# A change to a kernel

A Trainium2 kernel in Tile for eight cores. Each change is traced through the code before it is run; then its result is given, and at the end why.

## The inputs

From the reference program:

~~~python
D_MODEL = 1024
BATCH = 1
SEQ = 1024
DEPTH = 2
N_MIXERS = 2
N_POOL_LAYERS = (DEPTH + 1) // 2
N_MLSTM_LAYERS = DEPTH // 2
POOL_WINDOWS = (2, 4, 8, 16)
N_POOL_GROUPS = len(POOL_WINDOWS)
POOL_GROUP_DIM = D_MODEL // N_POOL_GROUPS
N_HEADS = 4
DV = D_MODEL // N_HEADS
DQK = DV // 2
CHUNK = 64
QK_W = N_HEADS * DQK
V_W = N_HEADS * DV
MLSTM_IN_W = 2 * QK_W + 2 * V_W + 2 * N_HEADS
D_FF = int(math.ceil(8 * D_MODEL / 3 / 256) * 256)
EPS = 1e-6
kernel_name = "hybrid_pool_mlstm_swiglu_trunk"
_drawn_inputs = setup_float32
def setup_float32(seed: int = 0) -> dict:
    key = jax.random.key(0)
    ks = jax.random.split(key, 16)
    f32 = jnp.float32
    nrm = lambda k, shape, s: jax.random.normal(k, shape, f32) * s
    fgate_bias = jnp.linspace(3.0, 6.0, N_HEADS, dtype=f32)
    gate_bias = jnp.concatenate([
        nrm(ks[6], (N_MLSTM_LAYERS, N_HEADS), 0.1),
        fgate_bias[None, :] + nrm(ks[7], (N_MLSTM_LAYERS, N_HEADS), 0.1)], axis=-1)
    return {
        "x": nrm(ks[0], (BATCH, SEQ, D_MODEL), 1.0),
        "pool_norm": 1.0 + nrm(ks[1], (N_POOL_LAYERS, D_MODEL), 0.02),
        "pool_w": nrm(ks[2], (N_POOL_LAYERS, N_POOL_GROUPS, POOL_GROUP_DIM, POOL_GROUP_DIM), POOL_GROUP_DIM ** -0.5),
        "pool_scale": 0.5 + nrm(ks[3], (N_POOL_LAYERS, D_MODEL), 0.05),
        "mlstm_norm": 1.0 + nrm(ks[4], (N_MLSTM_LAYERS, D_MODEL), 0.02),
        "mlstm_w_in": nrm(ks[5], (N_MLSTM_LAYERS, D_MODEL, MLSTM_IN_W), D_MODEL ** -0.5),
        "mlstm_gate_bias": gate_bias,
        "mlstm_head_norm": 1.0 + nrm(ks[8], (N_MLSTM_LAYERS, V_W), 0.02),
        "mlstm_w_out": nrm(ks[9], (N_MLSTM_LAYERS, V_W, D_MODEL), V_W ** -0.5),
        "ffn_norm": 1.0 + nrm(ks[10], (DEPTH, D_MODEL), 0.02),
        "ffn_w_in": nrm(ks[11], (DEPTH, D_MODEL, 2 * D_FF), D_MODEL ** -0.5),
        "ffn_w_out": nrm(ks[12], (DEPTH, D_FF, D_MODEL), D_FF ** -0.5),
        "final_norm": 1.0 + nrm(ks[13], (D_MODEL,), 0.02),
    }
def setup_float32(seed=0):
    import zlib
    import numpy as np
    out = dict(_drawn_inputs(seed))
    spreads = {}
    factors = {'pool_norm': 4.416, 'mlstm_norm': 3.206, 'mlstm_head_norm': 6.903, 'final_norm': 2.741}
    for name, (base, spread) in spreads.items():
        noise = np.random.default_rng([zlib.crc32(name.encode()), seed]).standard_normal(out[name].shape)
        drawn = base * np.exp(spread * noise) if base else spread * noise
        out[name] = __import__('jax').numpy.asarray(drawn.astype(out[name].dtype))
    for name, factor in factors.items():
        out[name] = (out[name] * factor).astype(out[name].dtype)
    return out
def setup_inputs():
    return {k: jnp.asarray(v).astype(jnp.bfloat16) for k, v in setup_float32(0).items()}
~~~

## The kernel

This version passes the check below. Parts that the changes do not touch are left out, as marked.

~~~python
import numpy as np
import ml_dtypes
import concourse.bass as bass
from concourse import mybir
from concourse.libnrt import (
    PhysicalAddress,
    get_dma_mask_from_physical,
    logical_to_physical_core_id,
)
F32 = mybir.dt.float32
BF16 = mybir.dt.bfloat16
ACTF = mybir.ActivationFunctionType
# ... lines 13 to 15 left out
D = 1024
KB = 8
T = 256
DFF = 2816
FH = DFF // 2
NF = FH // 128
# ... lines 22 to 33 left out
def _band_tables():
    band = np.zeros((4, 128, 4, 144), np.float32)
    band1 = np.zeros((128, 4, 128), np.float32)
# ... lines 37 to 66 left out
def kernel(tc, ins, outs):
# ... lines 68 to 71 left out
    pr = pid // 2
# ... lines 73 to 80 left out
    band1_d = nc.inline_tensor(band1_np.astype(bft).reshape(128, 4 * 128), name="bandd")
# ... lines 82 to 86 left out
    with ExitStack() as es:
        es.enter_context(tc.manual_schedule(engines={mybir.EngineType.PE, mybir.EngineType.Activation, mybir.EngineType.DVE}))
        const = es.enter_context(tc.tile_pool(name="const", bufs=1))
        wpool = es.enter_context(tc.tile_pool(name="wts", bufs=1))
        act_p = es.enter_context(tc.tile_pool(name="acts", bufs=1))
        work = es.enter_context(tc.tile_pool(name="work", bufs=3))
        ps = es.enter_context(tc.tile_pool(name="psum", bufs=1, space=bass.MemoryType.PSUM))
        def bank(dt=F32):
            return ps.tile([128, 512 if dt == F32 else 1024], dt, name="bank", tag="bank", bufs=8)
        SYNC = mybir.DependencyInfo(mybir.DependencyClass.Sync, mybir.DependencyReason.DATA)
        x = ins["x"]
        identb = const.tile([128, 128], BF16, name="identb")
        xh = act_p.tile([16, D], BF16, name="xh", tag="vt")
        xb = act_p.tile([128, 2, D], BF16, name="xb", tag="og")
        band = act_p.tile([128, 4, 144], BF16, name="band", tag="gT")
        band1 = act_p.tile([128, 4, 128], BF16, name="band1", tag="kw")
# ... lines 103 to 126 stand in the diff
            depth = depth_now[0]
            inst = nc.sync.dma_start(dst, src)
            if len(loads) >= depth:
                tc.add_manual_dep(inst.ins, loads[-depth].ins.name, SYNC, reason="few loads in flight")
            loads.append(inst)
        w_in = ins["ffn_w_in"]
        w_out = ins["ffn_w_out"]
        wi = [[None] * 4 for _ in range(2)]
        wo = [[None] * 4 for _ in range(2)]
        def load_ffn(l, small_loads=None):
            for c, (b0, nb) in enumerate(CHUNKS):
                n = nb * 128
                tg = wpool.tile([128, KB, n], BF16, name=f"wg{l}{c}", tag=f"wg{c}")
                tu = wpool.tile([128, KB, n], BF16, name=f"wu{l}{c}", tag=f"wu{c}")
                for kh in range(2):
                    for t_, off in ((tg, 0), (tu, DFF)):
                        src = w_in[l, :, bass.ds(par * FH + (off + b0 * 128), n)].rearrange("(kb p) n -> p kb n", p=128)
# ... lines 144 to 147 left out
            for c, (b0, nb) in enumerate(CHUNKS):
                t_ = wpool.tile([128, nb, D], BF16, name=f"wo{l}{c}", tag=f"wo{c}")
# ... lines 150 to 154 left out
        wm = ins["mlstm_w_in"]
        wgt = wpool.tile([128, KB, 4], BF16, name="wgt")
        tabs = const.tile([128, 3, 128], F32, name="tabs")
        tri, maskbig, identf = tabs[:, 0, :], tabs[:, 1, :], tabs[:, 2, :]
        gb = const.tile([128, 4], BF16, name="gb")
        coef = const.tile([128, 16], F32, name="coef")
        gfin = const.tile([128, D], BF16, name="gfin")
        def cols(off, n):
            return wm[0, :, bass.ds(off, n)].rearrange("(kb p) n -> p kb n", p=128)
        def small_loads():
            nc.sync.dma_start(tabs[:], tab_d[:, :].rearrange("p (a t) -> p a t", a=3))
            nc.sync.dma_start(gb[:, 0:2], ins["mlstm_gate_bias"][0, bass.ds(par * 2, 2)].partition_broadcast(128))
# ... lines 167 to 173 stand in the diff
        wv, wog = wvo[:, :, 0:512], wvo[:, :, 512:1024]
        wmo = wpool.tile([128, 4, D], BF16, name="wmo")
        nc.sync.dma_start(wgt[:, :, 0:2], cols(par * 2 + 3072, 2))
        nc.sync.dma_start(wgt[:, :, 2:4], cols(par * 2 + 3076, 2))
        for kh in range(2):
            ks = slice(kh * 4, kh * 4 + 4)
# ... lines 180 to 182 left out
        for kh in range(2):
            ks = slice(kh * 4, kh * 4 + 4)
            wload(wog[:, ks], cols(par * 512 + 2048, 512)[:, ks])
        wmo_src = ins["mlstm_w_out"][0].rearrange("(b p) d -> p b d", p=128)
        for kh in range(2):
            wload(wmo[:, kh * 2 : kh * 2 + 2], wmo_src[:, kh * 2 : kh * 2 + 2])
        load_ffn(1)
        nc.sync.dma_start(gfin[:], ins["final_norm"][:].partition_broadcast(128))
        nc.scalar.preload_act_table_set(LNEXP)
        ones1 = const.tile([128, 128], BF16, name="ones1")
        nc.vector.memset(ones1[:], 1.0)
        wrm = const.tile([128, 512], BF16, name="wrm")
        nc.vector.memset(wrm[:], 0.0)
        ssq = const.tile([128, 4], F32, name="ssq")
        nc.vector.memset(ssq[:], 1.0)
        epsb = const.tile([128, 1], F32, name="epsb")
        nc.vector.memset(epsb[:], EPS)
        lneps = const.tile([128, 1], F32, name="lneps")
        nc.vector.memset(lneps[:], float(np.log(EPS)))
        ones_d = const.tile([128, 128], BF16, name="ones_d")
        nc.vector.memset(ones_d[:], 1.0 / D)
        ones_h = const.tile([128, 128], BF16, name="ones_h")
        nc.vector.memset(ones_h[:], 1.0 / 256)
        onesf = const.tile([128, 128], F32, name="onesf")
        nc.vector.memset(onesf[:], 1.0)
        zer = const.tile([128, 128], F32, name="zer")
        nc.vector.memset(zer[:], 0.0)
        def keep_warm(n):
# ... lines 211 to 217 stand in the diff
        rs = const.tile([128, 4], F32, name="rs")
        def ssq_split(src, np_, c):
            nc.scalar.activation(junk[0][0:np_, :], src[:, 0:512], ACTF.Square, accum_out=ssq[0:np_, c : c + 1])
            nc.vector.scalar_tensor_tensor(
                junk[1][0:np_, :], src[:, 512:D], 1.0, src[:, 512:D], op0=ALU.mult, op1=ALU.mult, accum_out=ssv[0:np_, c : c + 1]
            )
        def rstd_small(dst, src):
            nc.scalar.activation(dst, src, ACTF.Ln, scale=1.0 / D, bias=epsb[:])
            nc.scalar.activation(dst, dst, ACTF.Exp, scale=-0.5)
        def transposes(b):
            xp = bank(BF16)
# ... lines 229 to 277 stand in the diff
            nc.scalar.activation(sq, src, ACTF.Square)
            return sq
        def norm_mm(sqp, sqs, n0, n1):
            n = n1 - n0
            for jj in range(n):
                nc.tensor.matmul(sqp, lhsT=ones_d[:], rhs=sqs[:, jj, :], start=n0 + jj == 0, stop=n0 + jj == KB - 1)
        def rstd(sqp, n):
            rb = work.tile([128, n], F32, name="rb", tag=f"rb{n}", bufs=2)
            nc.scalar.activation(rb[:], sqp, ACTF.Ln, bias=epsb[:])
            nc.scalar.activation(rb[:], rb[:], ACTF.Exp, scale=-0.5)
            return rb
        def scale_h(xn, gv, rb, hs):
            for j in range(KB):
# ... lines 291 to 318 stand in the diff
                norm_mm(sqp[:, 0:128], r[dq], dq * 4, dq * 4 + 4)
            rb = rstd(sqp[:, 0:128], 128)
            scale_h(xn, gv, rb, HS[hf])
        xn0 = act_p.tile([128, KB, T], BF16, name="xn0", tag="xn")
        a0 = act_p.tile([128, NF, T], BF16, name="a0", tag="ffa")
        fblk = [(c, i) for c, (b0, nb) in enumerate(CHUNKS) for i in range(nb)]
        def ffn0_mm(gus, fs, hs, by_k):
            order = [(f, half, k) for f in fs for half in range(2) for k in range(KB)]
            if by_k:
                order = [(f, half, k) for k in range(KB) for f in fs for half in range(2)]
            n = hs.stop - hs.start
            for f, half, k in order:
                c, i = fblk[f]
                nc.tensor.matmul(
# ... lines 333 to 339 stand in the diff
        def ffn0_act(gu, f):
# ... lines 341 to 362 stand in the diff
        rcv = act_p.tile([128, 3, 520], BF16, name="rcv")
        scv = act_p.tile([128, 3, 4], F32, name="scv")
        def pair_send(cc, pieces):
            for arm in tc.SwitchCoreId([POOL], n=128):
                dst = arm.pa.phys ^ 1
                assert dst == logical_to_physical_core_id(arm.logical ^ 1, 0, trn_type="TRN2")
# ... lines 369 to 375 left out
        def quad_send(cc, src, dst, sem):
            for arm in tc.SwitchCoreId([POOL], n=128):
# ... lines 378 to 386 left out
                for k in range(3):
                    pa, _ = _bounce(arm.pa.phys, dsts[k])
                    transfers.append(
                        bass.RemoteDMATransfer(
                            dma_engine_mask=masks[k],
                            srcs=[src],
                            dsts=[bass.Dst(dst[:, k, :], rid=pa.rid, pnc=pa.pnc, write_sem=sem.sem)],
# ... lines 394 to 399 left out
        def out_half(mm, hf, hook1=None, hook2=None):
            hs = HS[hf]
            for dq in range(2):
                op = bank()
                for jj in range(4):
                    if dq == 1 and jj == 0 and hook1:
                        hook1()
                    if dq == 1 and jj == 2 and hook2:
                        hook2()
                    mm(dq * 4 + jj, op[:, jj * 128 : (jj + 1) * 128], hs)
                nc.scalar.copy(sb[:, hf, dq, :], op[:])
                hq = hT[:, dq * 4 : dq * 4 + 4, hs]
                nc.vector.tensor_tensor(hq, hq, op[:].rearrange("p (j t) -> p j t", j=4), op=ALU.add)
        def send_half(cc, rv, hf, sems):
            inc = pair_send(cc, [(rv[:, hf, dq, :], sb[:, hf, dq, :], sems[hf * 2 + dq]) for dq in range(2)])
            for dq in range(2):
                cc.wait_inc(sems[hf * 2 + dq], inc, acquire=[rv[:, hf, dq, :]])
        def recv_half(rv, hf):
            hs = HS[hf]
            r = []
            for dq in range(2):
                hq = hT[:, dq * 4 : dq * 4 + 4, hs]
                nc.vector.tensor_tensor(hq, hq, rv[:, hf, dq, :].rearrange("p (j t) -> p j t", j=4), op=ALU.add)
                r.append(square(hq, 4))
# ... lines 424 to 433 stand in the diff
            nc.scalar.preload_act_table_set(LNEXP)
            def mm_ffn0(j, o, hs):
                for c, (b0, nb) in enumerate(CHUNKS):
                    for i in range(nb):
                        f = b0 + i
                        nc.tensor.matmul(
                            o, lhsT=wo[0][c][:, i, j * 128 : (j + 1) * 128], rhs=a0[:, f, hs], start=f == 0, stop=f == NF - 1
                        )
            xm = act_p.tile([128, KB, T], BF16, name="xm", tag="xn")
            st = {}
            out_half(mm_ffn0, 0)
            send_half(cc, rv0, 0, cc.sems[0:4])
            out_half(
                mm_ffn0,
                1,
                lambda: st.update(r=recv_half(rv0, 0)),
                lambda: norm_half(st["r"], 0, xm, g_ml),
            )
            send_half(cc, rv0, 1, cc.sems[0:4])
# ... lines 453 to 458 left out
            qT = act_p.tile([128, 2, T], BF16, name="qT")
# ... lines 460 to 503 left out
            def proj_k(tb):
                o = proj_T(wk, 2, HS[tb])
                nc.vector.tensor_copy(kT[:, :, HS[tb]], o)
            def proj_q(tb):
                o = proj_T(wq, 2, HS[tb])
                nc.scalar.activation(qT[:, :, HS[tb]], o, ACTF.Copy, scale=float(128**-0.5))
            def gate_ln(tb):
                nc.scalar.activation(og[:, tb], og[:, tb], ACTF.Ln, bias=1.0)
                nc.scalar.activation(og[:, tb], og[:, tb], ACTF.Exp, scale=-1.0)
            def gate_hn(tb):
                for b in range(4):
                    nc.vector.tensor_scalar(og[:, tb, b, :], og[:, tb, b, :], hn[:, b : b + 1], None, op0=ALU.mult)
            def proj_o(tb):
                o = proj_T(wog, 4, HS[tb])
                nc.scalar.activation(og[:, tb], o, ACTF.Exp, scale=-1.0)
                gate_ln(tb)
                gate_hn(tb)
            gates_v(0)
            r1 = recv_half(rv0, 1)
            proj_k(0)
            cums(0)
# ... lines 525 to 530 stand in the diff
            cums(1)
            bcasts(1)
            sc = act_p.tile([128, 4], F32, name="sc")
            nc.vector.tensor_copy(sc[:, 2:4], Ml[:, :, T - 1])
            nc.vector.tensor_copy(sc[:, 0:2], Bb[:, :, T - 1])
            quad_send(cc, sc[:], scv[:], cc.sems[8])
            nam = work.tile([128, 2], F32, name="nam", bufs=1)
            nc.vector.tensor_scalar(nam[:], sc[:, 2:4], -1.0, None, op0=ALU.mult)
            wst = work.tile([128, 2, 2], F32, name="wst", bufs=1)
            for h in range(2):
                nc.scalar.activation(wst[:, :, h], atok[:, :, h], ACTF.Exp, bias=nam[:, h : h + 1])
            kw = act_p.tile([128, 2, 2, 128], BF16, name="kw", tag="kw")
            ktp = bank(BF16)
            for tb in range(2):
                for h in range(2):
                    i = tb * 2 + h
                    nc.tensor.transpose(ktp[:, i * 128 : (i + 1) * 128], kT[:, h, HS[tb]], identb[:])
            proj_q(1)
            op1 = proj_T(wog, 4, HS[1])
# ... lines 550 to 575 left out
            quad_send(cc, msg[:], rcv[:], cc.sems[9])
# ... lines 577 to 579 left out
            e4 = work.tile([128, 2, 4], F32, name="e4", bufs=1)
            pr4 = work.tile([128, 2, 4, 3], F32, name="pr4", bufs=1)
            nc.vector.tensor_tensor(
                pr4[:],
                coef[:, 0:12].rearrange("p (a b) -> p a b", a=4).unsqueeze(1).to_broadcast([128, 2, 4, 3]),
                btot.unsqueeze(2).to_broadcast([128, 2, 4, 3]),
                op=ALU.mult,
            )
            nc.vector.tensor_reduce(e4[:], pr4[:], axis=AX.X, op=ALU.add)
            nc.vector.tensor_tensor(e4[:, :, 0:3], e4[:, :, 0:3], amax, op=ALU.add)
            nc.vector.tensor_tensor(e4[:], e4[:], coef[:, 12:16].unsqueeze(1).to_broadcast([128, 2, 4]), op=ALU.add)
            mprev = work.tile([128, 2], F32, name="mprev", bufs=1)
            nc.vector.tensor_reduce(mprev[:], e4[:], axis=AX.X, op=ALU.max)
            nc.vector.tensor_tensor(e4[:], e4[:], mprev[:].unsqueeze(2).to_broadcast([128, 2, 4]), op=ALU.subtract)
            cf = work.tile([128, 2, 4], F32, name="cf", bufs=1)
            nc.scalar.activation(cf[:], e4[:], ACTF.Exp)
            dn = work.tile([128, 2, T], F32, name="dn", bufs=1)
            dp = work.tile([128, 2, T], F32, name="dp", bufs=1)
# ... lines 598 to 604 stand in the diff
            Ss = [bank(), bank()]
            def decay(hf):
                hs = HS[hf]
                for h in range(2):
                    nc.vector.tensor_scalar(dn[:, h, hs], Ml[:, h, hs], mprev[:, h : h + 1], 0.0, op0=ALU.subtract, op1=ALU.min)
                nc.scalar.activation(cM[:, :, hs], dn[:, :, hs], ACTF.Exp)
                for h in range(2):
                    nc.vector.tensor_scalar(dp[:, h, hs], Ml[:, h, hs], mprev[:, h : h + 1], 0.0, op0=ALU.subtract, op1=ALU.max)
                nc.scalar.activation(inter[:, :, hs], dp[:, :, hs], ACTF.Exp, scale=-1.0)
                nc.vector.tensor_tensor(qS[:, :, hs], qT[:, :, hs], cM[:, :, hs], op=ALU.mult)
                S = Ss[hf]
                nb = hf + 1
                for h in range(2):
# ... lines 618 to 624 stand in the diff
                else:
                    nc.vector.tensor_tensor(P0[:].rearrange("p h t -> p (h t)"), Ss[0][:, 0:256], A0[:].rearrange("p h t -> p (h t)"), op=ALU.mult)
            def emax(hf):
                hs = HS[hf]
# ... lines 629 to 644 stand in the diff
                for h in range(2):
                    ps_ = [P1[:, h, 0, :], P1[:, h, 1, :]] if hf else [P0[:, h, :]]
                    for dv in range(2):
                        o = num[:, (h * 2 + dv) * 128 : (h * 2 + dv + 1) * 128]
                        for tb, p_ in enumerate(ps_):
                            nc.tensor.matmul(
                                o, lhsT=vt[:, tb, h * 256 + dv * 128 : h * 256 + (dv + 1) * 128], rhs=p_, start=h + dv + tb == 0, stop=False, skip_group_check=True
                            )
# ... lines 653 to 671 stand in the diff
                sqn = work.tile([128, 512], BF16, name="sqn", tag="sq", bufs=4)
                nc.scalar.activation(sqn[:], num[:], ACTF.Square)
                d2 = work.tile([128, 256], F32, name="d2", tag="d2", bufs=2)
                nc.scalar.activation(d2[:], den[:, 0:256], ACTF.Square, scale=float(EPS**0.5))
                for h in range(2):
                    for dv in range(2):
                        i = h * 2 + dv
                        nc.tensor.matmul(
                            den[:, 256 + h * 128 : 384 + h * 128], lhsT=ones_h[:], rhs=sqn[:, i * 128 : (i + 1) * 128], start=dv == 0, stop=dv == 1, skip_group_check=True
                        )
                return d2
            nos = [work.tile([128, 512], F32, name=f"no{i}", tag=("no", "dn")[i], bufs=1) for i in range(2)]
            def post_b(hf, num, den, d2):
                dv2 = d2[:].rearrange("p (h t) -> p h t", h=2)
                nc.vector.tensor_tensor(dv2, dv2, em[:, :, HS[hf]], op=ALU.max)
                nc.vector.tensor_tensor(d2[:], d2[:], den[:, 256:512], op=ALU.add)
                nc.scalar.activation(d2[:], d2[:], ACTF.Ln)
                nc.scalar.activation(d2[:], d2[:], ACTF.Exp, scale=-0.5)
                nc.vector.tensor_tensor(nos[hf][:], num[:], og[:, hf].rearrange("p b t -> p (b t)"), op=ALU.mult)
            def post_c(hf, d2):
                nc.vector.tensor_tensor(
                    gT[:, :, HS[hf]].rearrange("p (h v) t -> p h v t", h=2),
                    nos[hf][:].rearrange("p (h v t) -> p h v t", h=2, v=2),
                    d2[:].rearrange("p (h t) -> p h t", h=2).unsqueeze(2).to_broadcast([128, 2, 2, 128]),
# ... lines 696 to 723 stand in the diff
                gu = bank()
                n = min(2, NF - f0)
                for k in range(KB):
                    for f in range(f0, f0 + n):
                        c, i = fblk[f]
                        for half in range(2):
                            o = gu[:, half * 256 + (f - f0) * 128 : half * 256 + (f - f0 + 1) * 128]
                            nc.tensor.matmul(
                                o,
                                lhsT=wi[1][c][half][:, k, i * 128 : (i + 1) * 128],
                                rhs=xn1[:, k, HS[tb]],
                                start=k == 0 and half == 0 and f == f0,
                                stop=k == KB - 1,
                                skip_group_check=True,
                            )
                return gu, n
            def in_act(tb, f0, gu, n):
                sg = work.tile([128, T], F32, name="sg", tag="sg", bufs=2)
                nc.scalar.activation(sg[:, 0 : n * 128], gu[:, 0 : n * 128], ACTF.Silu)
                v = lambda ap: ap.rearrange("p (a t) -> p a t", a=n)
                nc.vector.tensor_tensor(a1[:, f0 : f0 + n, HS[tb]], v(gu[:, 256 : 256 + n * 128]), v(sg[:, 0 : n * 128]), op=ALU.mult)
            g0 = in_mm(0, 0)
            gate_hn(1)
            post_b(1, *nd1, d21)
            post_c(1, d21)
# ... lines 749 to 760 stand in the diff
        def out_mm(tb, half):
            fo = bank()
            hs = slice(half * 512, (half + 1) * 512)
            for jj in range(4):
                nc.tensor.matmul(
                    fo[:, jj * 128 : (jj + 1) * 128], lhsT=hb[:, half * 4 + jj, HS[tb]], rhs=identb[:], start=jj == 0, stop=False, skip_group_check=True
                )
            for f, (c, i) in enumerate(fblk):
                nc.tensor.matmul(
                    fo[:], lhsT=a1[:, f, HS[tb]], rhs=wo[1][c][:, i, hs], start=False, stop=f == NF - 1, skip_group_check=True
                )
            nc.scalar.copy(fsb[:, tb, hs], fo[:])
            return fo
        def own(t_, p_, *idx):
            return t_[(slice(64 * p_, 64 * p_ + 64),) + idx]
        def fsend(cc, tb, sems):
            pieces = []
            for half in range(2):
                hs = slice(half * 512, (half + 1) * 512)
                pieces.append((lambda p_, hs=hs: own(frv, 1 - p_, tb, hs), lambda p_, hs=hs: own(fsb, 1 - p_, tb, hs), sems[half]))
            inc = pair_send(cc, pieces)
            for half in range(2):
                cc.wait_inc(sems[half], inc, acquire=[frv[:, tb, half * 512 : (half + 1) * 512]])
# ... lines 784 to 789 left out
        def fnorm(tb):
# ... lines 791 to 795 left out
            nc.scalar.activation(yo[:, 640:D], fin[tb][:, 640:D], ACTF.Copy, scale=fs)
            return yo
        def gather(cc, tb, yo, sems):
            for arm in tc.SwitchCoreId([POOL], n=512):
# ... lines 800 to 806 left out
                cc.remote_dma(
                    own(gat, r % 2, r // 2, tb, slice(0, D)), own(yo, r % 2, slice(0, D)), remote_sem=sems[r // 2], pid=pa.pnc, routing_id=pa.rid, dma_engine_mask=m
                )
                if r == 0:
                    for s in range(4):
                        cc.wait_inc(sems[s], 16, acquire=[gat[:, s, tb, :]])
            for s in range(4):
# ... lines 814 to 829 stand in the diff
                g_ = in_mm(1, f0)
                if n_ in (1, 2):
                    fadd(0, n_ - 1, fo[n_ - 1])
                in_act(1, f0, *g_)
            nc.scalar.preload_act_table_set(LNEXP)
            yo = fnorm(0)
            gather(cc, 0, yo, cc.sems[4:8])
            fo = [out_mm(1, half) for half in range(2)]
            fsend(cc, 1, cc.sems[2:4])
            for half in range(2):
                fadd(1, half, fo[half])
            yo = fnorm(1)
            gather(cc, 1, yo, cc.sems[8:12])
~~~

## The check

Each version is built for the chip and then run in the instruction-level simulator with its race detector on. The run must end, and the outputs must be finite and agree with the reference within bounds. A version can fail by a data race, a semaphore race, a deadlock, NaN or inf, wrong values, a read of memory that it has not written, or a refusal by the build. The simulator fills memory that was never written with NaN and refuses most reads of bytes that still belong to an earlier tile. Tile gives a tile its slot at its first write; tiles of one tag take their slots in the order in which the code first writes them, while other ready work may be reordered; a deadlock over slots is found when the kernel is built.

## Change 1, to the kernel above

~~~diff
--- before.py
+++ after.py
@@ -103,24 +103,25 @@
         bandh = const.tile([16, 4, 16], BF16, name="bandh")
         vrow = const.tile([44, 128], BF16, name="vrow")
         pw = wpool.tile([128, 4, 2, 256], BF16, name="pw", tag="pw")
-        vsrc = (("pool_norm", 0, 8), ("pool_scale", 0, 8), ("ffn_norm", 0, 8), ("mlstm_norm", 0, 8), ("ffn_norm", 1, 8), ("mlstm_head_norm", 0, 4))
+        vsrc = (("pool_norm", 0, 8), ("pool_norm", 0, 8), ("ffn_norm", 0, 8), ("mlstm_norm", 0, 8), ("ffn_norm", 1, 8), ("mlstm_head_norm", 0, 4))
         def vload(eng, i):
             nm, li, n = vsrc[i]
             eng.dma_start(vrow[i * 8 : i * 8 + n, :], ins[nm][li, :].rearrange("(r c) -> r c", c=128))
         pws = ins["pool_w"][0].rearrange("g (cb p) d -> p g cb d", p=128)
+        sbc = act_p.tile([128, D], BF16, name="sbc", tag="yo1")
         nc.sync.dma_start(xb[:, 0, :], x[0, bass.ds(pr * T, 128), :])
         nc.scalar.dma_start(xh[:], x[0, bass.ds((pr * T + (D - 16)) % D, 16), :])
+        nc.sync.dma_start(xb[:, 1, :], x[0, bass.ds(pr * T + 128, 128), :])
         nc.scalar.dma_start(identb[:], ident_d[:, :])
+        vload(nc.sync, 0)
         nc.scalar.dma_start(band[:], band_d[bass.ds(pr, 1), :, :].rearrange("o s (g t) -> s (o g) t", g=4))
-        vload(nc.sync, 0)
-        vload(nc.sync, 1)
         nc.sync.dma_start(bandh[:], halo_d[bass.ds(pr, 1), :, :].rearrange("o s (g t) -> s (o g) t", g=4))
-        nc.sync.dma_start(xb[:, 1, :], x[0, bass.ds(pr * T + 128, 128), :])
         for i in range(2, 6):
             vload(nc.sync, i)
+        nc.sync.dma_start(band1[:], band1_d[:, :].rearrange("s (g t) -> s g t", g=4))
+        nc.sync.dma_start(sbc[:], ins["pool_scale"][0, :].partition_broadcast(128))
         for i in range(2):
             nc.sync.dma_start(pw[:, i * 2 : i * 2 + 2], pws[:, i * 2 : i * 2 + 2])
-        nc.sync.dma_start(band1[:], band1_d[:, :].rearrange("s (g t) -> s g t", g=4))
         loads = []
         depth_now = [4]
         def wload(dst, src):
@@ -167,7 +168,7 @@
             nc.sync.dma_start(gb[:, 2:4], ins["mlstm_gate_bias"][0, bass.ds(par * 2 + 4, 2)].partition_broadcast(128))
             nc.sync.dma_start(coef[:], coef_d[bass.ds(pr, 1), :].flatten().partition_broadcast(128))
         load_ffn(0, small_loads)
-        depth_now[0] = 2
+        depth_now[0] = 3
         wk = wpool.tile([128, KB, 256], BF16, name="wk")
         wq = wpool.tile([128, KB, 256], BF16, name="wq")
         wvo = wpool.tile([128, KB, 1024], BF16, name="wvo", tag="wvo")
@@ -211,7 +212,7 @@
             wps = bank()
             for _ in range(n):
                 nc.tensor.matmul(wps[:], lhsT=ones1[:], rhs=wrm[:], start=True, stop=True)
-        keep_warm(9)
+        keep_warm(14)
         junk = [act_p.tile([128, 512], BF16, name=f"junk{i}", tag=("yo", "yo1")[i]) for i in range(2)]
         ssv = const.tile([128, 4], F32, name="ssv")
         nc.vector.memset(ssv[:], 1.0)
@@ -229,49 +230,44 @@
             for j in range(KB):
                 nc.tensor.transpose(xp[:, j * 128 : (j + 1) * 128], xb[:, b, j * 128 : (j + 1) * 128], identb[:])
             return xp
+        vps = bank(BF16)
+        nc.tensor.transpose(vps[:, 0:44], vrow[:], identb[0:44, 0:44])
+        keep_warm(6)
         ssq_split(xb[:, 0, :], 128, 0)
         ssq_split(xh[:], 16, 1)
-        nc.vector.tensor_tensor(ssq[:, 0:2], ssq[:, 0:2], ssv[:, 0:2], op=ALU.add)
-        rstd_small(rs[:, 0:2], ssq[:, 0:2])
-        xps = [transposes(0)]
-        keep_warm(5)
+        ssq_split(xb[:, 1, :], 128, 2)
+        nc.vector.tensor_tensor(ssq[:, 0:3], ssq[:, 0:3], ssv[:, 0:3], op=ALU.add)
+        rstd_small(rs[:, 0:3], ssq[:, 0:3])
         vec = const.tile([128, 44], F32, name="vec")
-        g_pool, s_pool, g_ml, g_f = vec[:, 0:8], vec[:, 8:16], vec[:, 24:32], (vec[:, 16:24], vec[:, 32:40])
+        g_pool, g_ml, g_f = vec[:, 0:8], vec[:, 24:32], (vec[:, 16:24], vec[:, 32:40])
         hn = vec[:, 40:44]
+        nc.vector.tensor_copy(vec[:], vps[:, 0:44])
         bs0 = act_p.tile([128, 4, 144], BF16, name="bs0", tag="qI")
         bs1 = const.tile([128, 4, 128], BF16, name="bs1")
         bsh = const.tile([16, 4, 16], BF16, name="bsh")
         nc.vector.tensor_scalar(bs0[:], band[:], rs[:, 0:1], None, op0=ALU.mult)
         nc.vector.tensor_scalar(bsh[:], bandh[:], rs[0:16, 1:2], None, op0=ALU.mult)
-        xT = act_p.tile([128, KB, T], BF16, name="xT", tag="fin")
+        nc.vector.tensor_scalar(bs1[:], band1[:], rs[:, 2:3], None, op0=ALU.mult)
+        pws_ = wpool.tile([128, 4, 2, 256], BF16, name="pws", tag="wmo")
         HS = (slice(0, 128), slice(128, 256))
         ALLT = slice(0, T)
-        def xT_copy(b):
-            nc.scalar.copy(xT[:, :, HS[b]], xps[b][:].rearrange("p (j t) -> p j t", j=KB))
         hT = act_p.tile([128, KB, T], F32, name="hT")
         pooled = act_p.tile([128, KB, T], BF16, name="pooled", tag="sb")
-        def pool_band(hf):
-            hs = HS[hf]
-            pps = [bank(), bank()]
-            for q in range(2):
-                for jj in range(4):
-                    j = q * 4 + jj
-                    g = j // 2
-                    o = pps[q][:, jj * 128 : (jj + 1) * 128]
-                    js = slice(j * 128, (j + 1) * 128)
-                    bsd = bs1[:, g, :] if hf else bs0[:, g, 0:128]
-                    nc.tensor.matmul(o, lhsT=xb[:, hf, js], rhs=bsd, start=True, stop=False, skip_group_check=True)
-                    if hf:
-                        nc.tensor.matmul(o[:, 0:16], lhsT=xb[:, 0, js], rhs=bs0[:, g, 128:144], start=False, stop=True, skip_group_check=True)
-                    else:
-                        nc.tensor.matmul(o[:, 0:16], lhsT=xh[:, js], rhs=bsh[:, g, :], start=False, stop=True, skip_group_check=True)
-            if hf == 0:
-                vps = bank(BF16)
-                nc.tensor.transpose(vps[:, 0:44], vrow[:], identb[0:44, 0:44])
-                nc.vector.tensor_copy(vec[:], vps[:, 0:44])
-            for jj in range(4):
-                nc.scalar.activation(pooled[:, jj, hs], pps[0][:, jj * 128 : (jj + 1) * 128], ACTF.Copy, scale=g_pool[:, jj : jj + 1])
-                nc.vector.tensor_scalar(pooled[:, 4 + jj, hs], pps[1][:, jj * 128 : (jj + 1) * 128], g_pool[:, 4 + jj : 5 + jj], None, op0=ALU.mult)
+        def pool_band(g):
+            pp = bank()
+            for cb in range(2):
+                j = g * 2 + cb
+                o = pp[:, cb * T : (cb + 1) * T]
+                js = slice(j * 128, (j + 1) * 128)
+                nc.tensor.matmul(o[:, 0:144], lhsT=xb[:, 0, js], rhs=bs0[:, g, :], start=True, stop=False, skip_group_check=True)
+                nc.tensor.matmul(o[:, 128:256], lhsT=xb[:, 1, js], rhs=bs1[:, g, :], start=False, stop=False, skip_group_check=True)
+                nc.tensor.matmul(o[:, 0:16], lhsT=xh[:, js], rhs=bsh[:, g, :], start=False, stop=True, skip_group_check=True)
+            for cb in range(2):
+                j = g * 2 + cb
+                if g % 2:
+                    nc.vector.tensor_scalar(pooled[:, j, :], pp[:, cb * T : (cb + 1) * T], g_pool[:, j : j + 1], None, op0=ALU.mult)
+                else:
+                    nc.scalar.activation(pooled[:, j, :], pp[:, cb * T : (cb + 1) * T], ACTF.Copy, scale=g_pool[:, j : j + 1])
         def square(src, n):
             sq = work.tile([128, 512], BF16, name="sq", tag="sq", bufs=4)
             sq = sq[:].rearrange("p (j t) -> p j t", j=n)
@@ -291,28 +287,31 @@
                 nc.vector.scalar_tensor_tensor(
                     xn[:, j, hs], hT[:, j, hs], gv[:, j : j + 1], rb[:], op0=ALU.mult, op1=ALU.mult
                 )
-        def pool_mix(hf):
-            hs = HS[hf]
-            r = []
-            for q in range(2):
-                yp = bank()
-                for jj in range(4):
-                    g, db = q * 2 + jj // 2, jj % 2
-                    for cb in range(2):
-                        nc.tensor.matmul(
-                            yp[:, jj * 128 : (jj + 1) * 128],
-                            lhsT=pw[:, g, cb, db * 128 : (db + 1) * 128],
-                            rhs=pooled[:, g * 2 + cb, hs],
-                            start=cb == 0,
-                            stop=cb == 1,
-                        )
-                for jj in range(4):
-                    j = q * 4 + jj
-                    nc.vector.scalar_tensor_tensor(
-                        hT[:, j, hs], yp[:, jj * 128 : (jj + 1) * 128], s_pool[:, j : j + 1], xT[:, j, hs], op0=ALU.mult, op1=ALU.add
+        sqs = []
+        def pool_mix(g):
+            yp = bank()
+            for db in range(2):
+                j = g * 2 + db
+                o = yp[:, db * T : (db + 1) * T]
+                for cb in range(2):
+                    nc.tensor.matmul(
+                        o, lhsT=pws_[:, g, cb, db * 128 : (db + 1) * 128], rhs=pooled[:, g * 2 + cb, :], start=cb == 0, stop=False, skip_group_check=True
                     )
-                r.append(square(hT[:, q * 4 : q * 4 + 4, hs], 4))
-            return r
+                for b in range(2):
+                    nc.tensor.matmul(
+                        o[:, HS[b]], lhsT=xb[:, b, j * 128 : (j + 1) * 128], rhs=identb[:], start=False, stop=b == 1, skip_group_check=True
+                    )
+            hq = hT[:, g * 2 : g * 2 + 2, :]
+            yv = yp[:].rearrange("p (j t) -> p j t", j=2)
+            sq = work.tile([128, 512], BF16, name="sq", tag="sq", bufs=4)
+            sqv = sq[:].rearrange("p (j t) -> p j t", j=2)
+            if g % 2 == 0:
+                nc.vector.tensor_copy(hq, yv)
+                nc.vector.tensor_tensor(sqv, hq, hq, op=ALU.mult)
+            else:
+                nc.scalar.copy(hq, yv)
+                nc.scalar.activation(sqv, yv, ACTF.Square)
+            sqs.append(sqv)
         def norm_half(r, hf, xn, gv):
             sqp = bank()
             for dq in range(2):
@@ -333,7 +332,7 @@
                     gus[f][:, half * T + hs.start : half * T + hs.stop],
                     lhsT=wi[0][c][half][:, k, i * 128 : (i + 1) * 128],
                     rhs=xn0[:, k, hs],
-                    start=k == 0 and half == 0 if by_k else k == 0,
+                    start=k == 0 and (half == 0 or not by_k),
                     stop=k == KB - 1,
                     skip_group_check=True,
                 )
@@ -341,22 +340,22 @@
             sg = work.tile([128, T], F32, name="sg", tag="sg", bufs=2)
             nc.scalar.activation(sg[:], gu[:, 0:T], ACTF.Silu)
             nc.vector.tensor_tensor(a0[:, f, :], gu[:, T : 2 * T], sg[:], op=ALU.mult)
-        xT_copy(0)
-        pool_band(0)
-        ssq_split(xb[:, 1, :], 128, 2)
-        nc.vector.tensor_tensor(ssq[:, 2:3], ssq[:, 2:3], ssv[:, 2:3], op=ALU.add)
-        rstd_small(rs[:, 2:3], ssq[:, 2:3])
-        nc.vector.tensor_scalar(bs1[:], band1[:], rs[:, 2:3], None, op0=ALU.mult)
-        ra = pool_mix(0)
-        xps.append(transposes(1))
-        pool_band(1)
-        norm_half(ra, 0, xn0, g_f[0])
-        xT_copy(1)
-        gus = {f: bank() for f in range(5)}
-        ffn0_mm(gus, (0, 1), HS[0], True)
-        rb_ = pool_mix(1)
-        ffn0_mm(gus, (2, 3, 4), HS[0], False)
-        norm_half(rb_, 1, xn0, g_f[0])
+        for g in range(4):
+            nc.vector.tensor_tensor(
+                pws_[:, g], pw[:, g], sbc[:, g * 256 : (g + 1) * 256].unsqueeze(1).to_broadcast([128, 2, 256]), op=ALU.mult
+            )
+            pool_band(g)
+            if g:
+                pool_mix(g - 1)
+        pool_mix(3)
+        keep_warm(3)
+        sqp0 = bank()
+        for g in range(4):
+            norm_mm(sqp0[:, 0:T], sqs[g], g * 2, g * 2 + 2)
+        keep_warm(4)
+        rb0 = rstd(sqp0[:, 0:T], T)
+        scale_h(xn0, g_f[0], rb0, ALLT)
+        gus = {}
         sb = act_p.tile([128, 2, 2, 512], BF16, name="sb", tag="sb")
         rv0 = act_p.tile([128, 2, 2, 512], BF16, name="rv0", tag="rv0")
         rv1 = act_p.tile([128, 2, 2, 512], BF16, name="rv1", tag="rv1")
@@ -424,10 +423,12 @@
             return r
         shared = [rv0[:], rv1[:], rcv[:], scv[:]]
         with tc.collective(replica_groups=GROUPS, shared_outs=shared, sems=10, alternate_barrier_sems=True) as cc:
-            ffn0_mm(gus, (0, 1, 2, 3, 4), HS[1], False)
-            for f in range(5):
+            for f in range(2):
+                gus[f] = bank()
+            ffn0_mm(gus, (0, 1), ALLT, True)
+            for f in range(2):
                 ffn0_act(gus[f], f)
-            for f in range(5, NF):
+            for f in range(2, NF):
                 gus[f] = bank()
                 ffn0_mm(gus, (f,), ALLT, False)
                 ffn0_act(gus[f], f)
@@ -525,6 +526,8 @@
             proj_q(0)
             bcasts(0)
             norm_half(r1, 1, xm, g_ml)
+            frv = act_p.tile([128, 2, D], BF16, name="frv", tag="rv0")
+            nc.vector.memset(frv[:], 0.0)
             proj_o(0)
             gates_v(1)
             proj_k(1)
@@ -598,7 +601,7 @@
             cM = act_p.tile([128, 2, T], BF16, name="cM")
             inter = act_p.tile([128, 2, T], BF16, name="inter")
             em = work.tile([128, 2, T], F32, name="em", bufs=1)
-            qI = act_p.tile([128, 2, T], BF16, name="qI", tag="qI")
+            qI = act_p.tile([128, 2, 3, T], BF16, name="qI", tag="qI")
             qS = act_p.tile([128, 2, T], BF16, name="qS")
             P0 = act_p.tile([128, 2, 128], BF16, name="P0")
             P1 = act_p.tile([128, 2, 2, 128], BF16, name="P1")
@@ -618,7 +621,6 @@
                     for tb in range(nb):
                         i = h * nb + tb
                         nc.tensor.matmul(S[:, i * 128 : (i + 1) * 128], lhsT=kT[:, h, HS[tb]], rhs=qS[:, h, hs], start=True, stop=True)
-                nc.vector.tensor_tensor(qI[:, :, hs], qT[:, :, hs], inter[:, :, hs], op=ALU.mult)
             def weigh(hf):
                 if hf:
                     nc.vector.tensor_tensor(P1[:].rearrange("p h b t -> p (h b t)"), Ss[1][:], A1[:].rearrange("p h b t -> p (h b t)"), op=ALU.mult)
@@ -629,16 +631,17 @@
                 for h in range(2):
                     nc.vector.scalar_tensor_tensor(em[:, h, hs], Ml[:, h, hs], mprev[:, h : h + 1], Bb[:, h, hs], op0=ALU.max, op1=ALU.add)
                 nc.scalar.activation(em[:, :, hs], em[:, :, hs], ACTF.Exp, bias=lneps[:], scale=-2.0)
-            cacc = work.tile([128, 514], F32, name="cacc", bufs=1)
-            cpv = act_p.tile([128, 514], BF16, name="cpv")
-            hv = [slice(h * 257, h * 257 + 257) for h in range(2)]
+            def scale_q(hf):
+                for h in range(2):
+                    for k in range(3):
+                        nc.vector.scalar_tensor_tensor(
+                            qI[:, h, k, HS[hf]], qT[:, h, HS[hf]], cf[:, h, k : k + 1], inter[:, h, HS[hf]], op0=ALU.mult, op1=ALU.mult
+                        )
             decay(0)
-            for h in range(2):
-                nc.scalar.activation(cacc[:, hv[h]], rcv[:, 0, hv[h]], ACTF.Copy, scale=cf[:, h, 0:1])
             weigh(0)
-            for h in range(2):
-                nc.vector.scalar_tensor_tensor(cacc[:, hv[h]], rcv[:, 1, hv[h]], cf[:, h, 1:2], cacc[:, hv[h]], op0=ALU.mult, op1=ALU.add)
-                nc.vector.scalar_tensor_tensor(cpv[:, hv[h]], rcv[:, 2, hv[h]], cf[:, h, 2:3], cacc[:, hv[h]], op0=ALU.mult, op1=ALU.add)
+            scale_q(0)
+            emax(0)
+            decay(1)
             def numden(hf):
                 hs = HS[hf]
                 num, den = bank(), bank()
@@ -653,19 +656,20 @@
                     for tb, p_ in enumerate(ps_):
                         nc.tensor.matmul(den[:, h * 128 : (h + 1) * 128], lhsT=ones1[:], rhs=p_, start=h + tb == 0, stop=False, skip_group_check=True)
                 for h in range(2):
-                    for dv in range(2):
-                        o = num[:, (h * 2 + dv) * 128 : (h * 2 + dv + 1) * 128]
+                    for k in range(3):
+                        for dv in range(2):
+                            o = num[:, (h * 2 + dv) * 128 : (h * 2 + dv + 1) * 128]
+                            nc.tensor.matmul(
+                                o, lhsT=rcv[:, k, h * 257 + dv * 128 : h * 257 + (dv + 1) * 128], rhs=qI[:, h, k, hs], start=False, stop=k == 2, skip_group_check=True
+                            )
                         nc.tensor.matmul(
-                            o, lhsT=cpv[:, h * 257 + dv * 128 : h * 257 + (dv + 1) * 128], rhs=qI[:, h, hs], start=False, stop=True, skip_group_check=True
+                            den[:, h * 128 : (h + 1) * 128],
+                            lhsT=rcv[:, k, h * 257 + 256 : h * 257 + 257].to_broadcast([128, 128]),
+                            rhs=qI[:, h, k, hs],
+                            start=False,
+                            stop=k == 2,
+                            skip_group_check=True,
                         )
-                    nc.tensor.matmul(
-                        den[:, h * 128 : (h + 1) * 128],
-                        lhsT=cpv[:, h * 257 + 256 : h * 257 + 257].to_broadcast([128, 128]),
-                        rhs=qI[:, h, hs],
-                        start=False,
-                        stop=True,
-                        skip_group_check=True,
-                    )
                 return num, den
             gT = act_p.tile([128, 4, T], BF16, name="gT", tag="gT")
             def post_a(hf, num, den):
@@ -696,28 +700,28 @@
                     op=ALU.mult,
                 )
             nd0 = numden(0)
-            emax(0)
             keep_warm(3)
             d20 = post_a(0, *nd0)
-            decay(1)
+            keep_warm(8)
             post_b(0, *nd0, d20)
             weigh(1)
             post_c(0, d20)
-            keep_warm(6)
             def mm_ml(j, o, hs):
                 for b in range(4):
                     nc.tensor.matmul(o, lhsT=wmo[:, b, j * 128 : (j + 1) * 128], rhs=gT[:, b, hs], start=b == 0, stop=b == 3)
             xn1 = act_p.tile([128, KB, T], BF16, name="xn1", tag="xn")
             out_half(mm_ml, 0)
             send_half(cc, rv1, 0, cc.sems[4:8])
+            scale_q(1)
             nd1 = numden(1)
-            gate_ln(1)
             d21 = post_a(1, *nd1)
-            emax(1)
             r0 = recv_half(rv1, 0)
-            keep_warm(4)
+            keep_warm(3)
             norm_half(r0, 0, xn1, g_f[1])
             keep_warm(3)
+            gate_ln(1)
+            emax(1)
+            hb = wpool.tile([128, KB, T], BF16, name="hb", tag="pw")
             FS = list(range(0, NF, 2))
             a1 = act_p.tile([128, NF, T], BF16, name="a1", tag="ffa")
             def in_mm(tb, f0):
@@ -749,12 +753,10 @@
             g1 = in_mm(0, 2)
             out_half(mm_ml, 1)
             send_half(cc, rv1, 1, cc.sems[4:8])
+            nc.scalar.activation(hb[:, :, HS[0]], hT[:, :, HS[0]], ACTF.Copy, scale=0.5)
             in_act(0, 0, *g0)
             in_act(0, 2, *g1)
         gat = wpool.tile([128, 4, 2, D], BF16, name="gat", tag="wvo")
-        frv = act_p.tile([128, 2, D], BF16, name="frv", tag="rv0")
-        nc.vector.memset(frv[:], 0.0)
-        hb = act_p.tile([128, KB, T], BF16, name="hb", tag="rv1")
         fsb = act_p.tile([128, 2, D], BF16, name="fsb", tag="fsb")
         fin = [act_p.tile([128, D], F32, name=f"fin{i}", tag=("fin", "fin1")[i]) for i in range(2)]
         fss = work.tile([128, 4], F32, name="fss", bufs=1)
@@ -814,16 +816,15 @@
                 eng = nc.sync if s % 2 == 0 else nc.sync
                 eng.dma_start(out[0, (s * 2 + tb) * 128 : (s * 2 + tb + 1) * 128, :], gat[:, s, tb, :], cond=pid == 0)
         with tc.collective(replica_groups=GROUPS, shared_outs=[frv[:], gat[:]], sems=12, alternate_barrier_sems=True) as cc:
-            g2, g3 = in_mm(0, 4), in_mm(0, 6)
+            g2, g3, g4 = in_mm(0, 4), in_mm(0, 6), in_mm(0, 8)
             nc.scalar.preload_act_table_set(LNEXP)
             r1 = recv_half(rv1, 1)
             norm_half(r1, 1, xn1, g_f[1])
             in_act(0, 4, *g2)
             in_act(0, 6, *g3)
-            for f0 in FS[4:]:
-                in_act(0, f0, *in_mm(0, f0))
-                hs = HS[(f0 - 8) // 2]
-                nc.scalar.activation(hb[:, :, hs], hT[:, :, hs], ACTF.Copy, scale=0.5)
+            in_act(0, 8, *g4)
+            in_act(0, 10, *in_mm(0, 10))
+            nc.scalar.activation(hb[:, :, HS[1]], hT[:, :, HS[1]], ACTF.Copy, scale=0.5)
             fo = [out_mm(0, half) for half in range(2)]
             fsend(cc, 0, cc.sems[0:2])
             for n_, f0 in enumerate(FS):
~~~

### Trace

1. The diff, hunk by hunk.
   - Loads: entry 1 of `vsrc` becomes `pool_norm`. `vload(nc.sync, 1)` goes. New `sbc` has tag `yo1` in `act_p`. The order of the `xb`, `band1` and `pw` DMAs moves.
   - `depth_now[0]` goes from 2 to 3; `keep_warm(9)` becomes 14.
   - Head: the transpose of `vrow`, three `ssq_split` calls in a row, `vec` copied early, `bs1` built early, new `pws_` with tag `wmo` in `wpool`; `xT` goes.
   - `pool_band(g)` and `pool_mix(g)` work by group over 256 tokens; `sqs` collects squares under tag `sq`.
   - `ffn0_mm` start flag; `gus` now two banks inside the first collective.
   - `frv` (tag `rv0`) is set inside the first collective.
   - `qI` grows to [128, 2, 3, T]; `scale_q` replaces `cacc` and `cpv`; `numden` reads `rcv` directly.
   - `gate_ln(1)`, `emax` and `decay(1)` move; `hb` takes tag `pw`; the tail takes `g4`.

2. The `vrow` rows. `vload` writes `vrow[i * 8 : i * 8 + n, :]`. The remaining calls are `vload(nc.sync, 0)`, rows 0–7, and `for i in range(2, 6)`, rows 16–23, 24–31, 32–39 and 40–43. Nothing writes rows 8–15. Is row 8 read? `nc.tensor.transpose(vps[:, 0:44], vrow[:], identb[0:44, 0:44])` takes all 44 rows, and `tensor_copy(vec[:], vps[:, 0:44])` carries the columns on. `vrow` has its own tag in `const`, so these bytes are never written. The Trainium skill's TensorE page gives a PE transpose as `in.T @ identity`, with the data passing through the array. Columns 8–15 of `vec` no longer have a name, but the read itself exists. This is a fault for run time, if the build gets that far.

3. Tag `yo1`, bufs=1. The first two holders in code order of first write are `sbc`, by `nc.sync.dma_start(sbc[:], ...partition_broadcast(128))`, then `junk[1]`, by the `scalar_tensor_tensor(junk[1][0:np_, :], ...)` of `ssq_split(xb[:, 0, :], 128, 0)`. `junk[1]` can have the slot only when `sbc` is released. When is `sbc` last read? In `for g in range(4): nc.vector.tensor_tensor(pws_[:, g], pw[:, g], sbc[...])`, at g = 3.
   Both instructions are on DVE. The code asks for `tc.manual_schedule` with DVE among the engines. Read as program order, `junk[1]` at the head of DVE waits for a multiply that stands behind it on the same engine: a cycle. If DVE could be reordered, the four multiplies need only `pw`, `sbc` and a slot for `pws_`, and could come first. So this cycle depends on the meaning of `manual_schedule`, and the slot for `pws_` has to be examined.

4. Tag `wmo`, bufs=1. `wmo = wpool.tile([128, 4, D], BF16, name="wmo")` has no tag argument, so its tag is its name, `wmo`. `pws_` has `tag="wmo"` in the same pool: one slot of 8192 bytes, with 4096 used by `pws_`.
   Code order of first writes: `wload(wmo[:, kh * 2 : kh * 2 + 2], wmo_src[...])` stands in the load section, before `load_ffn(1)` and before `preload_act_table_set(LNEXP)`. The first write of `pws_` stands much later, in the g loop. The `tile()` call for `pws_` does not count. So `wmo` takes the slot first and `pws_` waits for its release.
   What is the last read of `wmo`? `mm_ml`: `lhsT=wmo[:, b, j * 128 : (j + 1) * 128], rhs=gT[:, b, hs]`, run in `out_half(mm_ml, 0)` and `out_half(mm_ml, 1)`. These need `gT`, which comes from `post_c`, from `num`, from `qT`, `kT` and `vt`, from `xm`, from `hT` after the first FFN, from `xn0`, and so from `hT` as `pool_mix` writes it. `pool_mix(0)` multiplies `lhsT=pws_[:, g, cb, ...]`.
   So `pws_` waits for `mm_ml`, and `mm_ml` waits for `pws_` through data. This cycle does not use engine order, so no reordering opens it. For it to open, `pws_` would have to be written before `wmo`, against the order in the code. Neither the larger `depth_now` nor DMA speed changes this, and the slot cycle is met while the kernel is built.

5. It also settles step 3: the multiplies that would release `sbc` cannot run, so `junk[1]` waits under either reading of `manual_schedule`.

6. PSUM in `pool_band`. For cb = 0, the first matmul writes columns 0–143 with start=True and clears the bits of the whole bank. The second writes 128–255: 128–143 add, 144–255 overwrite, as the skill's PSUM page says for clear bits. The third adds to 0–15. cb = 1 starts after group 0 is complete and clears bits only, not data. It closes.

7. `pool_mix`: `o` is 256 columns, cb = 0 starts, cb = 1 adds, then the identity matmuls add xb into both halves. db = 1 starts after db = 0 is complete. The residual is kept without `xT`. The four `sq` tiles (g = 0..3) meet bufs=4 and are read by the four `norm_mm` calls before a fifth is made. It closes.

8. `ffn0_mm`: `k == 0 and (half == 0 or not by_k)` equals the old expression `k == 0 and half == 0 if by_k else k == 0` in both cases. `gus` gets f = 0, 1, then 2 to 10, which is `NF` = 11. It closes.

9. `qI` and `numden`. `scale_q(0)` writes k = 0..2 for the first half and `scale_q(1)` the second, each before its `numden`. `cf[:, h, k : k + 1]` is on the query side and `rcv[:, k, ...]` on the key side, so the sum over k equals the old `cpv` product. The stationary operand is bf16 in SBUF, with 128 columns. `qI` is 3072 bytes against 1152 for `bs0`; `cacc` (2056) and `cpv` (1028) go, so growth is small.

10. `frv` takes the slot of `rv0` after `recv_half(rv0, 1)`, its last reader; both are 4096 bytes. `hb` follows `pw`, 4096 bytes each, with the last read of `pw` in the g loop. The tail runs f0 = 4, 6, 8, 10 and `hb` is written for both halves before `out_mm`. These close.

11. Weighing. The slot cycle on tag `wmo` holds on every schedule and the build finds it, so it is met first; the `yo1` cycle stands beside it. The unwritten rows 8–15 of `vrow` would be met only in a run. The forecast is a deadlock over slots at build time.

Verdict before the run: it deadlocks (chance of passing: 3 in 100).

### Result

The version deadlocked.

~~~text
concourse.bass_interp.DeadlockException: Deadlock detected!
Tile junk1_271 (needed by I-285, InstTensorScalarPtr from kernel.py::222) is waiting for a slot of tag 'yo1' of pool 'acts' (bufs=1); all of that tag's slots are held by sbc_126.
Tile wg10_200 (needed by I-202, InstDMACopy from kernel.py::129) is waiting for a slot of tag 'wg0' of pool 'wts' (bufs=1); all of that tag's slots are held by wg00_147.
If the tiles on a line above must be live at the same time, raise bufs= for their tag or give some of them another tag.
Core 0, ins I-203, InstDMACopy from kernel.py::129 deadlocked waiting for instruction I-202, InstDMACopy from kernel.py::129 to start in instruction I-203
Core 0, ins I-204, InstDMACopy from kernel.py::129 deadlocked waiting for instruction I-203, InstDMACopy from kernel.py::129 to start in instruction I-204
Core 0, ins I-210, InstDMACopy from kernel.py::129 deadlocked waiting for instruction I-209, InstDMACopy from concourse/kernel
~~~

## Trying a fix

Step 3 found it: `junk1_271`, needed by I-285, waits for tag `yo1`, held by `sbc_126`. Steps 4 and 2 name the faults behind it, tag `wmo` and the unwritten `vrow` rows. All three need mending; the slots of `fin` and `fin1` stand free in the head.

~~~diff
--- before.py
+++ after.py
@@ -109,5 +109,5 @@
             eng.dma_start(vrow[i * 8 : i * 8 + n, :], ins[nm][li, :].rearrange("(r c) -> r c", c=128))
         pws = ins["pool_w"][0].rearrange("g (cb p) d -> p g cb d", p=128)
-        sbc = act_p.tile([128, D], BF16, name="sbc", tag="yo1")
+        sbc = act_p.tile([128, D], BF16, name="sbc", tag="fin")
         nc.sync.dma_start(xb[:, 0, :], x[0, bass.ds(pr * T, 128), :])
         nc.scalar.dma_start(xh[:], x[0, bass.ds((pr * T + (D - 16)) % D, 16), :])
@@ -117,5 +117,5 @@
         nc.scalar.dma_start(band[:], band_d[bass.ds(pr, 1), :, :].rearrange("o s (g t) -> s (o g) t", g=4))
         nc.sync.dma_start(bandh[:], halo_d[bass.ds(pr, 1), :, :].rearrange("o s (g t) -> s (o g) t", g=4))
-        for i in range(2, 6):
+        for i in range(1, 6):
             vload(nc.sync, i)
         nc.sync.dma_start(band1[:], band1_d[:, :].rearrange("s (g t) -> s g t", g=4))
@@ -249,5 +249,5 @@
         nc.vector.tensor_scalar(bsh[:], bandh[:], rs[0:16, 1:2], None, op0=ALU.mult)
         nc.vector.tensor_scalar(bs1[:], band1[:], rs[:, 2:3], None, op0=ALU.mult)
-        pws_ = wpool.tile([128, 4, 2, 256], BF16, name="pws", tag="wmo")
+        pws_ = act_p.tile([128, 4, 2, 256], BF16, name="pws", tag="fin1")
         HS = (slice(0, 128), slice(128, 256))
         ALLT = slice(0, T)
~~~

`sbc` (2048 bytes) and `pws_` (4096) are last read in the head, long before `fin` and `fin1` (4096 each) are first written, so no slot grows and neither cycle remains. All 44 rows of `vrow` are loaded. Risk remains in left-out users of these tags, in the early `frv` inside the collective, and in space: `qI` and a new tag `rb256` add 3968 bytes against 3084 freed. These weigh less than the closed cycles. Chance of passing: 80 in 100.

The patched version passed the check.

The run confirms that the patched version passes, though it was not run on a chip. The three edits were run together, so none is proven alone. They cure the slot order and fill rows 8–15 of `vrow`, giving up no part of the change but the skipped load of those rows. That no left-out tile needs `fin` or `fin1` early was a guess, which the pass supports. Entry 1 of `vsrc` still loads `pool_norm` a second time, into rows whose `vec` columns have no name. Dropping that load alone would leave rows 8–15 unwritten again, because the transpose takes all 44 rows of `vrow`.

## Why change 1 failed

A tile gets its slot at its first write, in code order within a tag, and with bufs=1 the next holder waits for the last use of the one before. With DVE in `tc.manual_schedule`, a DVE reader of the earlier holder that stands behind the later holder's first write on DVE can never release it. Here the earlier holder is `sbc`, last read by the `pws_` multiplies, and the later one is `junk[1]`, first written in `ssq_split` ahead of them. Before the change, `yo1` had no `sbc` in front of `junk[1]`, and `wmo` had its slot to itself.

On a chip. The build stops while the instructions are being ordered, so no program exists and nothing reaches a chip.

The trace in hindsight. The forecast was right. Step 11 rested it on `wmo`, but the cause is in step 3: it names the `yo1` wait that the message prints, with the cycle left open there on the meaning of `manual_schedule`; the message fits DVE in program order. Step 11 is false in "so it is met first", said of `wmo`: the message lists `junk1_271` and `wg10_200` as waiting, and `pws_` is not among them, since its first write stands behind I-285 on DVE. Step 4's `wmo` cycle follows from the code but was not run to; the patched version lacks it, as `pws_` moved to tag `fin1`. Step 2's unwritten rows 8–15 of `vrow` are real in the code, not run; in the patched version `range(1, 6)` loads them.

To carry over. When a change gives a new tile an existing bufs=1 tag, list the tag's holders by first write, then check that no use of the earlier holder waits for the next holder's first write, either by standing behind it on an in-order engine or through any chain of dependencies.
